# A change to a kernel

A Trainium2 kernel in raw Bass. Each change is traced through the code before it is run; then its result is given, and at the end why.

## The inputs

From the reference program:

~~~python
D_MODEL = 1024
BATCH = 1
SEQ = 256
DEPTH = 2
CHUNK = 64
N_MIXERS = 2
GLA_HEADS = 4
GLA_DK = D_MODEL // 2
GLA_DV = D_MODEL
GLA_DK_HEAD = GLA_DK // GLA_HEADS
GLA_DV_HEAD = GLA_DV // GLA_HEADS
GLA_GATE_RANK = 16
GLA_GATE_TAU = 16.0
GLA_IN_WIDTH = 2 * GLA_DK + 2 * GLA_DV + GLA_GATE_RANK
ATT_HEADS = 16
ATT_HEAD_DIM = D_MODEL // ATT_HEADS
LEFT_CHUNKS = 8
BAND = (LEFT_CHUNKS + 1) * CHUNK
MAX_REL = 128
N_REL = 2 * MAX_REL + 1
D_FF = 4 * D_MODEL
DEEPNORM_ALPHA = (2.0 * DEPTH) ** 0.25
DEEPNORM_BETA = (8.0 * DEPTH) ** -0.25
LN_EPS = 1e-5
RMS_EPS = 1e-6
NEG_INF = -1e30
N_GLA_LAYERS = (DEPTH + 1) // 2
N_ATT_LAYERS = DEPTH // 2
DEPTH_2 = 1
POOL_WIDTH = D_MODEL // 2
POOL_GROUPS = 4
POOL_GROUP_DIM = POOL_WIDTH // POOL_GROUPS
POOL_WINDOWS = (2, 4, 8, 16)
N_HEADS = 8
HEAD_DIM = 64
ATTN_WIDTH = N_HEADS * HEAD_DIM
ROT_DIM = HEAD_DIM // 4
ROPE_THETA = 500000.0
IDX_HEADS = 8
IDX_DIM = 64
TOPK_MAX = 256
Q_BLOCK = 128
N_BRANCH = 2
D_FF_2 = 2816
def setup_inputs(seed=0):
    out = dict(first_inputs(seed))
    for name, value in second_inputs(seed + 1).items():
        if name != "x":
            out[name + "_2"] = value
    return out
def setup_inputs(seed=0):
    import zlib
    import numpy as np
    out = dict(_drawn_inputs(seed))
    spreads = {}
    factors = {'gla_b_gk': 4.377,
     'gla_g_norm': 6.865,
     'att_b_in': 4.776,
     'att_rel_bias': 4.151,
     'conv_b_2': 4.264}
    for name, (base, spread) in spreads.items():
        noise = np.random.default_rng([zlib.crc32(name.encode()), seed]).standard_normal(out[name].shape)
        drawn = base * np.exp(spread * noise) if base else spread * noise
        out[name] = __import__('jax').numpy.asarray(drawn.astype(out[name].dtype))
    for name, factor in factors.items():
        out[name] = (out[name] * factor).astype(out[name].dtype)
    return out
~~~

## The kernel

This version passes the check below. Parts that the changes do not touch are left out, as marked.

~~~python
from contextlib import ExitStack
import numpy as np
import concourse.bass as bass
from concourse import mybir
F32 = mybir.dt.float32
F32R = mybir.dt.float32r
I32 = mybir.dt.int32
ACT = mybir.ActivationFunctionType
ALU = mybir.AluOpType
AX = mybir.AxisListType
P = 128
D = 1024
KT = D // P
S = 256
ST = S // P
DEPTH = 2
CHUNK = 64
NCH = S // CHUNK
GLA_H, GLA_DK, GLA_DV, GLA_RANK = 4, 128, 256, 16
ATT_H, HD = 16, 64
MAX_REL = 128
D_FF = 4096
ALPHA = (2.0 * DEPTH) ** 0.25
LN_EPS, RMS_EPS = 1e-5, 1e-6
# ... lines 25 to 27 left out
ATT2_H = 8
# ... lines 29 to 34 left out
CW = 2048
N_RAW, N_SPLIT, N_ADA_RING = 4, 2, 3
ADA_COLS = 6 * D
ADA_CHUNKS = KT * ADA_COLS // CW
# ... lines 39 to 52 left out
VEC = {}
_at = 0
for _name, _n in VEC_PARTS:
    VEC[_name] = _at
    _at += _n
N_VEC = _at
class Tok:
    def __init__(self, sem, base, loop=None, step=None):
        self.sem, self.base, self.loop, self.step = sem, base, loop, step
    def value(self, loop, i):
        if self.loop is None:
            return self.base
        step = self.step if self.step is not None else self.loop.per.get(self.sem, 0)
        if self.loop is loop:
            return self.base + step * i
        return self.base + step * (self.loop.n - 1)
# ... lines 69 to 82 left out
class Queues:
# ... lines 84 to 86 left out
        self.done = {k: sem(f"{k}_done") for k in self.items}
        self.count = {}
        self.loop = None
# ... lines 90 to 94 left out
        self.count[s] = self.count.get(s, 0) + by
        return Tok(s, self.count[s], self.loop)
    def add(self, engine, make, waits, inc=None, by=1):
        flat = []
        def spread(ws):
            for w in ws:
                if isinstance(w, (list, tuple)):
                    spread(w)
                elif w is not None:
                    flat.append(w)
        spread(waits)
        s = self.done[engine] if inc is True else inc
        tok = self.token(s, by) if s is not None else None
        self.items[engine].append((make, flat, s, by, self.loop))
        return tok
    def pe(self, make, *waits, inc=None):
        return self.add("pe", make, waits, inc)
    def act(self, make, *waits, inc=True):
        return self.add("act", make, waits, inc)
    def dve(self, make, *waits, inc=True):
        return self.add("dve", make, waits, inc)
    def pool(self, make, *waits, inc=True):
        return self.add("pool", make, waits, inc)
    def repeat(self, n, body):
        loop = Loop(n)
        marks = {k: len(v) for k, v in self.items.items()}
        self.loop = loop
        body(loop)
        self.loop = None
        for s, per in loop.per.items():
            self.count[s] += per * (n - 1)
        for k, v in self.items.items():
            inside = v[marks[k]:]
            if inside:
                v[marks[k]:] = [(loop, inside)]
    def emit(self, name, e):
        seen = {}
        def wait(w, loop):
# ... lines 133 to 137 left out
            if seen.get(id(w.sem), 0) < v:
# ... lines 139 to 158 left out
def build(nc, weights, ada, vecs, x_in, w_gk2, rel_bias, pool_w, rope, pool_count, out):
    with ExitStack() as ctx:
        def sb(name, shape, dt=F32):
            return ctx.enter_context(nc.sbuf_tensor(name, shape, dt))
        def sem(name):
            return ctx.enter_context(nc.semaphore(name))
# ... lines 165 to 167 left out
        ada_raw = [sb(f"ada_raw{i}", [P, CW]) for i in range(N_ADA_RING)]
        raw_full = [sem(f"raw_full{i}") for i in range(N_RAW)]
        hi_full = [sem(f"hi_full{i}") for i in range(N_SPLIT)]
        lo_full = [sem(f"lo_full{i}") for i in range(N_SPLIT)]
        chunk_done = sem("chunk_done")
        ada_full = [sem(f"ada_full{i}") for i in range(N_ADA_RING)]
        ada_used = sem("ada_used")
        bank_free = [sem(f"bank_free{i}") for i in range(2)]
        vec_in, x_arrived, w2_in = sem("vec_in"), sem("x_arrived"), sem("w2_in")
# ... lines 177 to 180 left out
        res = sb("res", [P, KT, S])
        dev = sb("dev", [P, KT, S])
        act_hi = sb("act_hi", [P, KT, S], F32R)
        act_lo = sb("act_lo", [P, KT, S], F32R)
        vec = sb("vec", [P, N_VEC])
        mods = [sb(f"mods{i}", [P, 48]) for i in range(DEPTH)]
        norm_scale = sb("norm_scale", [P, 2, KT])
        gate1 = sb("gate1", [P, KT])
# ... lines 189 to 196 stand in the diff
        arena_at = nc.sbuf_base
# ... lines 198 to 207 left out
        ps = ctx.enter_context(nc.psum_tensor("ps", [P, 8, 512], F32))
# ... lines 209 to 215 stand in the diff
            return vec[:, VEC[name] + n:VEC[name] + n + 1]
# ... lines 217 to 254 left out
        def products(hi, lo, wide, nk, outs, m_hi, m_lo, k0=0, ready=None, fresh=True, token_major=False):
# ... lines 256 to 275 left out
        def project(evac, act_k=KT, ready=None, wide=256, token_major=False, cols=None, m=None, nk=KT):
# ... lines 277 to 289 left out
            done = chunk_products(j, products(hi, lo, wide, nk, outs, hi_m, lo_m, ready=ready,
                                              token_major=token_major), waits=[free])
            evac(work[b].rearrange("p (n t) -> p n t", n=2), done, bank_free[b])
            return done
        def accumulate(outs, m, nk=KT, wide=256, waits=(), ready=None):
            j, hi, lo = next_chunk()
            return chunk_products(j, products(hi, lo, wide, nk, outs, *m, ready=ready), waits=waits)
        def y_tiles(first, n):
            return [(y_acc[:, first + i, :], 2 + (first + i) // 2) for i in range(n)]
        ada_state = {"n": 0}
        def ada_chunk(extra=()):
# ... lines 301 to 311 left out
            else:
                t = q.add("dve", lambda e: e.scalar_tensor_tensor(out=a, in0=ada_raw[r][:, :], scalar=c_act[:, k:k + 1],
                                                                  in1=a, op0=ALU.mult, op1=ALU.add),
                          [landed, before], ada_used)
            ada_state["tok"] = t
            return t
        def mods_of(layer, g, *waits):
            first = 16 * g
            m_ps = ps[:, 7, 0:16]
            t = None
            for n in range(16):
                t = pe(lambda e, n=n: e.matmul(ps[:, 7, n:n + P], ada_acc[:, (first + n) * P:(first + n + 1) * P],
                                               ones_sq[:, :], start=True, stop=True, skip_group_check=True),
                       *((ada_state["tok"], ada_state.get("mods"), consts, waits) if n == 0 else ()),
                       inc=True if n == 15 else None)
            b = VEC["b_ada"] + 48 * layer + first
            ada_state["mods"] = dve(lambda e: e.tensor_tensor(mods[layer][:, first:first + 16], m_ps,
                                                              vec[:, b:b + 16], ALU.add), t)
            ada_state["summed"] = t
            return ada_state["mods"]
        def mod(layer, which, n=None):
            if n is None:
                return mods[layer][:, which * KT:(which + 1) * KT]
            return mods[layer][:, which * KT + n:which * KT + n + 1]
        def queue_ada_loads():
            for n in range(N_ADA_RING):
                q.add("pool", lambda e, n=n: e.dma_start(ada_raw[n][:, :], ada[n]), [], ada_full[n], 16)
            total = DEPTH * ADA_CHUNKS
            def body(loop):
                for u in range(N_ADA_RING):
                    n = N_ADA_RING + u
                    q.add("pool", lambda e, u=u: e.dma_start(
                        ada_raw[u][:, :], ada[bass.ds(loop.i * N_ADA_RING + N_ADA_RING + u, 1), :, :].squeeze(0)),
# ... lines 345 to 355 stand in the diff
        consts = consts[-1]
# ... lines 357 to 360 left out
        g_sg = ar("sg", [P, KT, S])
# ... lines 362 to 387 left out
        t = pool(lambda e: e.affine_select(out=bwd_v, in_=bwd_v, compare_op=ALU.is_gt, fill=0.0, base=0,
                                           pattern=[[0, ST], [-1, P]], channel_multiplier=1))
        pool(lambda e: e.memset(fwd_v[0:CHUNK, :, CHUNK:P], 0.0), t)
        gla_consts = pool(lambda e: e.memset(bwd_v[CHUNK:P, :, 0:CHUNK], 0.0), t)
        queue_ada_loads()
        def queue_weight_loads():
            j = 0
            while j < len(SIZES):
                run = 1
# ... lines 397 to 399 left out
                if run >= 2:
                    j0 = j
                    def body(loop):
                        for u in range(4):
                            jj = j0 + u
                            size = SIZES[jj]
                            freed = Tok(lo_full[jj % 2], (jj - 4) // 2 + 1, q.loop, 2)
                            q.add("sp", lambda e, jj=jj, size=size: e.dma_start(
                                weight_raw[jj % 4][:, 0:size],
                                weights[bass.ds(loop.i * 4 + jj, 1), :, 0:size].squeeze(0)),
                                [freed], raw_full[jj % 4], 16)
                    q.repeat(run, body)
# ... lines 412 to 418 stand in the diff
                    j += 1
        queue_weight_loads()
# ... lines 421 to 433 stand in the diff
                    t = pe(lambda e, k=k: e.matmul(mean_ps, ones_d[:, :], dev[:, k, :], start=(k == 0),
# ... lines 435 to 437 left out
                cent = []
# ... lines 439 to 442 left out
            else:
                cent = [z_toks[2 * h:2 * h + 2] for h in range(4)]
            sq_t = []
# ... lines 446 to 471 stand in the diff
                        op0=ALU.mult, op1=ALU.add), y_done, x_toks[k], *free_dev))
            return out_t
        state = {}
        def layer_norm_stage(idx, y_done, gate_t, sc, sh, next_vec_t):
# ... lines 476 to 479 left out
            if sc is not None:
# ... lines 481 to 484 left out
                t2 = dve(lambda e: e.tensor_tensor(norm_scale[:, 1, :], norm_scale[:, 1, :], sh, ALU.add), t1)
# ... lines 486 to 529 stand in the diff
                                                       ALU.mult), t)
        for _ in range(KT):
            ada_chunk()
        for j in range(N_SPLIT):
# ... lines 534 to 545 stand in the diff
        project(evac_gk, wide=P, ready=ready)
# ... lines 547 to 554 left out
        gate_read = zt[-1]
# ... lines 556 to 573 left out
        def evac_to(dst, eng, scale=1.0, key=None):
            def evac(b, done, s):
                box.setdefault(key, []).append(
                    q.add("act", lambda e: e.activation(dst, b, ACT.Copy, scale=scale), [done], s) if eng == "act"
                    else q.add("dve", lambda e: e.tensor_scalar(dst, b, scale, None, ALU.mult), [done], s))
# ... lines 579 to 597 left out
        a_ps = ps[:, 2, :].rearrange("p (a t) -> p a t", a=4)
# ... lines 599 to 605 stand in the diff
            prev = gh.get(h - 1)
            for t in range(ST):
                c = slice(t * P, (t + 1) * P)
                pe(lambda e, t=t, c=c: e.matmul(a_ps[:, t, :], g_kn[:, h, c], g_q[:, h, c], start=True, stop=True,
                                                skip_group_check=True), kn_t, qf_t, gate_read, prev and prev["a"])
# ... lines 611 to 634 left out
        def gla_out(h):
# ... lines 636 to 644 left out
            for v in range(2):
                for c in range(1, NCH):
                    o_mm = pe(lambda e, v=v, c=c: e.matmul(
                        o_ps[:, v, c * CHUNK:(c + 1) * CHUNK], g_st[:, c - 1, v * P:(v + 1) * P],
# ... lines 649 to 671 stand in the diff
        for h in range(GLA_H):
            gla_scores(h)
            project(evac_g(h))
# ... lines 675 to 688 stand in the diff
            for n in range(KT // tiles):
                done = accumulate(y_tiles(n * tiles, tiles), m or (act_hi, act_lo), nk=nk, wide=wide,
                                  waits=waits if n == 0 else (), ready=ready if n == 0 else None)
                if ada_n:
# ... lines 693 to 701 stand in the diff
        def up_down(tag, ready, y_read, n_blocks, n_tiles, evac_up, buffers, in_loop=None, after_first=None, after_loop=None):
# ... lines 703 to 707 left out
                def evac(b, done, s):
                    buf[("split", p)] = evac_up(block, p, b, done, s, buf[("y", p)], buf[("split", p)])
# ... lines 710 to 751 left out
        def mlp(tag, ready, y_read, in_loop=None, after_first=None, after_loop=None):
# ... lines 753 to 771 left out
        def ada_step(k, k_col, g, extra):
            n = ada_state["n"]
            a = ada_acc[:, g * CW:(g + 1) * CW]
            landed = Tok(ada_full[n % N_ADA_RING], (n // N_ADA_RING + 1) * 16, q.loop, 16 if q.loop else None)
            ada_state["n"] += 1
            r = n % N_ADA_RING
            if k == 0:
                return q.add("dve", lambda e: e.tensor_scalar(a, ada_raw[r][:, :], c_act[:, 0:1], None, ALU.mult),
                             [landed, extra], ada_used)
            return q.add("dve", lambda e: e.scalar_tensor_tensor(out=a, in0=ada_raw[r][:, :], scalar=k_col(), in1=a,
                                                                 op0=ALU.mult, op1=ALU.add), [landed, extra], ada_used)
        def gate_plus_one(layer, which):
            return dve(lambda e: e.tensor_scalar(gate1[:, :], mod(layer, which), 1.0, None, ALU.add),
                       ada_state["mods"], state.get("z"))
        state["arena_free"] = everything()
        gt = gate_plus_one(0, 2)
        ready = layer_norm_stage(0, y_done, gt, mod(0, 4), mod(0, 3), ada_state["mods"])
# ... lines 789 to 802 left out
        y_done = mlp("mlp0", ready, state["z"], ada_loop, ada_first, ada_last)
# ... lines 804 to 808 left out
        ready = layer_norm_stage(1, y_done, gt, mod(1, 1), mod(1, 0), ada_state["mods"])
# ... lines 810 to 843 left out
            def turn(h):
                s, pp = s_sb[h % 2], pt_ps[h % 2]
                old = h_of.get(h - 2, {})
                for a in range(3):
                    t = pe(lambda e, a=a: e.matmul(pp[:, a, :], s[:, a * P:(a + 1) * P], ident[:, :], is_transpose=True,
                                                   start=True, stop=True, skip_group_check=True),
                           h_of[h]["scaled"], old.get("pt"), free, inc=True if a == 2 else None)
                h_of[h]["turned"] = t
                h_of[h]["pt"] = act(lambda e: e.activation(pt_sb[h % n_pt], pp, ACT.Copy), t,
                                    h_of.get(h - n_pt, {}).get("pv"), free)
# ... lines 854 to 877 left out
        arena_free = state["arena_free"]
        masked = []
        box = {}
# ... lines 881 to 887 left out
            def evac(b, done, s):
                t = act(lambda e: e.activation(dst[:, first % KT, :], b[:, 0, :], ACT.Identity,
                                               bias=v_of("att_b", first)), done, arena_free)
                t2 = q.add("act", lambda e: e.activation(dst[:, first % KT + 1, :], b[:, 1, :], ACT.Identity,
                                                         bias=v_of("att_b", first + 1)), [done, arena_free], s)
                box.setdefault("qk", []).extend([t, t2])
# ... lines 894 to 906 left out
        scores, turn, values = attention("att", at_q, at_k, at_v, ATT_H, bias1, out_tile1, at_s,
                                         [x[:, :, :] for x in at_pt], at_st, [arena_free, state["ps_free"]])
# ... lines 909 to 934 left out
        y_done = out_projection(att_ready, waits=[fr])
# ... lines 936 to 939 left out
        ready = layer_norm_stage(2, y_done, gt, mod(1, 4), mod(1, 3), ada_state["mods"])
        y_done = mlp("mlp1", ready, state["z"])
# ... lines 942 to 945 left out
        ready, _ = rms_stage("norm_mix", z)
        ar = Arena("mix")
        arena_free = state["arena_free"]
# ... lines 949 to 954 left out
        m_up = ar("up", [P, 4, S])
        m_ik = ar("ik", [P, S])
        m_iw = ar("iw", [P, ST, IDX_H])
        m_q, m_k = ar("q", [P, 4, S]), ar("k", [P, 4, S])
        m_v = ar("v", [P, ST, 512])
# ... lines 960 to 975 left out
        box = {}
        j, hi, lo = next_chunk()
# ... lines 978 to 998 left out
        done = chunk_products(j, groups, waits=[Tok(bank_free[b], w // 2)])
# ... lines 1000 to 1003 left out
        def rope_tiles(x, n, tok):
            rp = ps[:, 7, 0:n * S].rearrange("p (a t) -> p a t", a=n)
            mm = pe(lambda e: e.matmul(rp, rot_t, x, start=True, stop=True, skip_group_check=True), tok, t_tab,
                    rope_state["free"], inc=True)
            a, b = rope_tmp[0][:, 0:n, :], rope_tmp[1][:, 0:n, :]
            cb, sbb = (v.unsqueeze(1).broadcast_to([P, n, S]) for v in (cos_t, sin_t))
            t1 = dve(lambda e: e.tensor_tensor(a, x, cb, ALU.mult), tok, t_tab, rope_state["free"])
            t2 = dve(lambda e: e.tensor_tensor(b, rp, sbb, ALU.mult), mm)
            t3 = dve(lambda e: e.tensor_tensor(x, a, b, ALU.add), t1, t2)
            rope_state["free"] = [t3]
            return t3
        def evac_plain(dst, first, key, n=2):
            def evac(b, done, s):
                box.setdefault(key, []).append(q.add("act", lambda e: e.activation(
                    dst[:, first:first + n, :], b[:, 0:n, :], ACT.Copy), [done, arena_free], s))
            return evac
        background = []
        def drip(n):
            for _ in range(min(n, len(background))):
                background.pop(0)()
# ... lines 1024 to 1058 left out
        for a, cols, n in ((0, slice(0, P), P), (1, slice(P, 3 * P), S)):
# ... lines 1060 to 1076 left out
        q_t = [rope_tiles(m_q[:, 0:2, :], 2, box["q"][0])]
        drip(6)
# ... lines 1079 to 1109 stand in the diff
                           h)]
        scores, turn, values = attention(
# ... lines 1112 to 1114 left out
        def pool_group(g, first_tok):
# ... lines 1116 to 1126 left out
            t2 = dve(lambda e: e.tensor_tensor(u[:, 0:16], o[:, 0:16], u[:, 0:16], ALU.subtract), t1)
# ... lines 1128 to 1135 stand in the diff
        mix_ready, pool_mm = [], []
        for half in range(2):
# ... lines 1138 to 1147 left out
            for i in range(2):
                g = 2 * half + i
                h = rounded[i]
                t1 = dve(lambda e, g=g, i=i, mp=mp: e.tensor_scalar(rstd[:, :], mp[:, i, :], v_of("pool_scale", g), None,
                                                                    ALU.mult), rounded, prev_t)
# ... lines 1153 to 1171 stand in the diff
                done = accumulate(y_tiles(4 * n, 4), m, nk=4, wide=512, waits=waits if n == 0 else (),
# ... lines 1173 to 1179 left out
        in_done = Tok(chunk_done, stream["j"] - 4)
# ... lines 1181 to 1189 left out
        y_done = out_projection(merged_ready, waits=[prod2])
# ... lines 1191 to 1194 left out
        ready, _ = rms_stage("norm_ffn", [[z[k], keep[k]] for k in range(KT)])
        ar = Arena("conv")
        cv = [ar(f"cv{i}", [P, 2, S]) for i in range(2)]
        sig = [ar(f"sig{i}", [P, S]) for i in range(2)]
        hid_hi = [ar(f"hi{i}", [P, 1, S], F32R) for i in range(2)]
        hid_lo = [ar(f"lo{i}", [P, 1, S], F32R) for i in range(2)]
        arena_free = state["arena_free"]
        def evac_conv(block, p, b, done, s, y_tok, split_tok):
# ... lines 1203 to 1213 left out
            a = dve(lambda e: e.scalar_tensor_tensor(
                out=cv[p][:, 0, 2:S], in0=b[:, 0, 0:S - 2], scalar=col("conv_w", 0, 0), in1=cv[p][:, 0, 2:S],
                op0=ALU.mult, op1=ALU.add), t1[0])
# ... lines 1217 to 1225 stand in the diff
            return dve(lambda e: e.tensor_tensor(hid_lo[p][:, 0, :], cv[p][:, 0, :], hid_hi[p][:, 0, :].bitcast(F32),
                                                 ALU.subtract), h, t, y_tok)
        y_done = up_down("conv", ready, z, FT2, 1, evac_conv, (hid_hi, hid_lo))
        z = residual([y_done], None, [[k] for k in keep], 1.0, state["dev_free"])
        _, xs = rms_stage("norm_final", z, next_u=False)
# ... lines 1231 to 1251 left out
def _tiles(w, c0, n, k0=0, nk=KT):
    return w[k0 * P:(k0 + nk) * P, c0:c0 + n].reshape(nk, P, n).transpose(1, 0, 2).reshape(P, nk * n)
def _weights(a):
    parts = []
# ... lines 1256 to 1263 left out
        up = [_tiles(w1, 256 * i, 256) for i in range(n)]
# ... lines 1265 to 1273 left out
    w = a["w_in_2"][0]
# ... lines 1275 to 1283 stand in the diff
    w = a["w_up_2"][0]
    up = [_tiles(np.concatenate([w[:, f * P:(f + 1) * P], w[:, D_FF2 + f * P:D_FF2 + (f + 1) * P]], 1), 0, 256)
# ... lines 1286 to 1323 left out
    vec = np.concatenate([
        _cols(a["c"][0]), _cols(a["b_ada"]), _cols(a["ln_g"]), _cols(a["ln_b"]), _cols(a["gla_b_gk"][0]),
        _cols(a["gla_g_norm"][0]), _cols(a["att_b_in"][0]), _cols(a["pool_scale_2"][0]), _cols(a["norm_mix_g_2"][0]),
        _cols(a["norm_ffn_g_2"][0]), _cols(a["conv_b_2"][0]), _cols(a["conv_w_2"][0]), _cols(a["norm_final_g_2"])], 1)
    key, query = np.arange(S)[None, :], P + np.arange(P)[:, None]
    rel = np.clip(query - key, -MAX_REL, MAX_REL) + MAX_REL
    count = np.zeros((P, 4, 16), np.float32)
# ... lines 1331 to 1346 left out
~~~

## The check

Each version is built for the chip and then run in the instruction-level simulator with its race detector on. The run must end, and the outputs must be finite and agree with the reference within bounds. A version can fail by a data race, a semaphore race, a deadlock, NaN or inf, wrong values, a read of memory that it has not written, or a refusal by the build. The simulator fills memory that was never written with NaN and refuses most reads of bytes that still belong to an earlier tile.

## Change 1, to the kernel above

~~~diff
--- before.py
+++ after.py
@@ -189,8 +189,10 @@
         c_act = sb("c_act", [P, KT])
         ident = sb("ident", [P, P])
         ones_d = sb("ones_d", [P, P])
-        eps = sb("eps", [P, 2])
+        minus_half = sb("minus_half", [P, ST])
+        root = sb("root", [P, 2 * ST])
         rstd = sb("rstd", [P, S])
+        diag = rstd[:, :].rearrange("p (t n) -> p t n", t=ST)
         ones_sq = sb("ones_sq", [P, P])
         square = sb("square", [P, KT, S])
         alpha_ln = sb("alpha_ln", [P, 2, KT])
@@ -209,7 +211,7 @@
         work = [ps[:, b, :] for b in range(2)]
         y_acc = ps[:, 2:6, :].rearrange("p a (b n) -> p (a b) n", b=2)
         mean_ps = ps[:, 6, 0:S]
-        var_ps = ps[:, 7, 0:S]
+        rstd_ps = ps[:, 7, S:2 * S]
         q = Queues(nc, sem)
         pe, act, dve, pool = q.pe, q.act, q.dve, q.pool
         def v_of(name, n=0):
@@ -345,11 +347,10 @@
                         [Tok(ada_used, n - N_ADA_RING + 1, q.loop, N_ADA_RING)], ada_full[u], 16)
             q.repeat(total // N_ADA_RING - 1, body)
         t_vec = q.add("sp", lambda e: e.dma_start(vec[:, :], vecs), [], vec_in, 16)
-        t_load = [t_vec, q.add("sp", lambda e: e.dma_start(res[:, :, :], x_in), [], x_arrived, 16)]
+        t_load = [t_vec, q.add("sp", lambda e: e.dma_start(res[:, :, :], x_in), [Tok(ada_used, 3)], x_arrived, 16)]
         consts = [pool(lambda e: e.memset(ones_sq[:, :], 1.0)),
                   pool(lambda e: e.memset(ones_d[:, :], 1.0 / D)),
-                  pool(lambda e: e.memset(eps[:, 0:1], LN_EPS)),
-                  pool(lambda e: e.memset(eps[:, 1:2], RMS_EPS))]
+                  pool(lambda e: e.memset(minus_half[:, :], -0.5))]
         t = pool(lambda e: e.memset(ident[:, :], 0.0))
         consts.append(pool(lambda e: e.affine_select(out=ident[:, :], in_=ident[:, :], compare_op=ALU.not_equal,
                                                      fill=1.0, base=0, pattern=[[-1, P]], channel_multiplier=1), t))
@@ -412,7 +413,7 @@
                     j += 4 * run
                 else:
                     size = SIZES[j]
-                    freed = Tok(lo_full[j % 2], (j - 4) // 2 + 1) if j >= 4 else Tok(ada_used, 3 + j)
+                    freed = Tok(lo_full[j % 2], (j - 4) // 2 + 1) if j >= 4 else Tok(ada_used, 5 + j)
                     q.add("sp", lambda e, j=j, size=size: e.dma_start(weight_raw[j % 4][:, 0:size],
                                                                       weights[j, :, 0:size]),
                           [freed], raw_full[j % 4], 16)
@@ -421,13 +422,51 @@
         def split_activation(src, n, hi, lo, *waits, free=()):
             h = act(lambda e: e.activation(hi, src, ACT.Copy), *waits, *free)
             return [h, dve(lambda e: e.tensor_tensor(lo, src, hi.bitcast(F32), ALU.subtract), h, *waits, *free)]
-        def modulate(k, src, a, b, tmp, ready, free):
-            h = act(lambda e: e.activation(act_hi[:, k, :], src, ACT.Identity, bias=b, scale=a), ready, *free)
-            t = dve(lambda e: e.tensor_scalar(tmp, src, a, b, ALU.mult, ALU.add), ready, *free)
-            lo = dve(lambda e: e.tensor_tensor(act_lo[:, k, :], tmp, act_hi[:, k, :].bitcast(F32), ALU.subtract),
-                     h, t)
-            return [h, lo]
-        def norm(eps_col, z_toks, centre, layer_vec, x_of, u_of, free):
+        def modulate(src, a, b, tmp, ready):
+            def first(k):
+                scale, bias = a(k), b(k) if b else 0.0
+                how = ACT.Identity if b else ACT.Copy
+                h = act(lambda e: e.activation(act_hi[:, k, :], src(k), how, bias=bias, scale=scale), ready(k))
+                if k % 2:
+                    t = act(lambda e: e.activation(tmp(k), src(k), how, bias=bias, scale=scale), ready(k))
+                elif b:
+                    t = dve(lambda e: e.tensor_scalar(tmp(k), src(k), scale, bias, ALU.mult, ALU.add), ready(k))
+                else:
+                    t = dve(lambda e: e.tensor_scalar(tmp(k), src(k), scale, None, ALU.mult), ready(k))
+                return [h, t]
+            def second(k, ht):
+                return dve(lambda e: e.tensor_tensor(act_lo[:, k, :], tmp(k), act_hi[:, k, :].bitcast(F32),
+                                                     ALU.subtract), ht)
+            return first, second
+        def pipelined(n, first, second, before=None):
+            out, f = [], {}
+            for k in range(n + 1):
+                if k < n:
+                    if before:
+                        before(k)
+                    f[k] = first(k)
+                if k:
+                    out.append([f[k - 1], second(k - 1, f[k - 1])])
+            return out
+        def inverse_root(tiles, toks, count, eps_value, free, bank_free_toks=()):
+            n = len(tiles)
+            for t in range(ST):
+                for k in range(n):
+                    mm = pe(lambda e, k=k, t=t: e.matmul(ps[:, 7, t * P:(t + 1) * P], tiles[k][:, t * P:(t + 1) * P],
+                                                         ones_sq[:, :], start=(k == 0 and t == 0), stop=(k == n - 1),
+                                                         skip_group_check=True),
+                            toks[k] if t == 0 else None, free if k == t == 0 else None,
+                            inc=True if (t, k) == (ST - 1, n - 1) else None)
+            m = dve(lambda e: e.tensor_scalar(root[:, 0:ST], ps[:, 7, 0:ST * P:P], 1.0 / count, eps_value, ALU.mult,
+                                              ALU.add), mm, state.get("root"))
+            p = pool(lambda e: e.tensor_tensor(root[:, 2:2 + ST], root[:, 0:ST], minus_half[:, :], ALU.pow), m, consts)
+            dg = [dve(lambda e, t=t: e.tensor_scalar(diag[:, t, :], ident[:, :], root[:, 2 + t:3 + t], None, ALU.mult),
+                      p, state.get("diag"), state.get("rstd_free")) for t in range(ST)]
+            state["root"] = dg
+            state["diag"] = pe(lambda e: e.matmul(rstd_ps, ones_sq[:, :], rstd[:, :],
+                                                  start=True, stop=True, skip_group_check=True), dg, inc=True)
+            return state["diag"]
+        def norm(eps_value, z_toks, centre, x_of, u_of, free):
             t = None
             if centre:
                 for k in range(KT):
@@ -446,26 +485,31 @@
             for h in range(4):
                 sq_t.append(act(lambda e, h=h: e.activation(square[:, 2 * h:2 * h + 2, :], dev[:, 2 * h:2 * h + 2, :],
                                                             ACT.Square), cent[h], *free))
-            for k in range(KT):
-                t = pe(lambda e, k=k: e.matmul(var_ps, ones_d[:, :], square[:, k, :], start=(k == 0),
-                                               stop=(k == KT - 1), skip_group_check=True), sq_t[k // 2],
-                       *(free if k == 0 else ()), inc=True if k == KT - 1 else None)
-            a = act(lambda e: e.activation(rstd[:, :], var_ps, ACT.Ln, bias=eps[:, eps_col:eps_col + 1]), t, *free)
-            r = act(lambda e: e.activation(rstd[:, :], rstd[:, :], ACT.Exp, scale=-0.5), a)
-            ready, used = [], []
-            for k in range(KT):
-                nt = dve(lambda e, k=k: e.tensor_tensor(dev[:, k, :], dev[:, k, :], rstd[:, :], ALU.mult), r,
-                         sq_t[k // 2], cent[k // 2])
-                ready.append(u_of(k, nt))
-                used.append(nt)
-            xs = [x_of(k, used[k]) for k in range(KT)]
+            r = inverse_root([square[:, k, :] for k in range(KT)], [sq_t[k // 2] for k in range(KT)], D,
+                             eps_value, free)
+            used = {}
+            def before(k):
+                used[k] = dve(lambda e, k=k: e.tensor_tensor(dev[:, k, :], dev[:, k, :], rstd_ps, ALU.mult), r,
+                              sq_t[k // 2], cent[k // 2])
+            if u_of:
+                first, second = u_of(lambda k: used[k])
+                ready = pipelined(KT, first, second, before)
+            else:
+                ready = []
+                for k in range(KT):
+                    before(k)
+            state["rstd_read"] = used[KT - 1]
+            xs = [x_of(k, used[k]) for k in range(KT)] if x_of else []
             return ready, xs
         def residual(y_done, gate, x_toks, scale_x, free_dev):
             out_t = []
             for k in range(KT):
                 if gate is None:
-                    out_t.append(dve(lambda e, k=k: e.tensor_tensor(dev[:, k, :], y_acc[:, k, :], res[:, k, :], ALU.add),
-                                     y_done, x_toks[k], *free_dev))
+                    if k % 2 == 0:
+                        t = dve(lambda e, k=k: e.tensor_tensor(dev[:, k:k + 2, :], y_acc[:, k:k + 2, :],
+                                                               res[:, k:k + 2, :], ALU.add),
+                                y_done, x_toks[k], x_toks[k + 1], *free_dev)
+                    out_t.append(t)
                 else:
                     out_t.append(dve(lambda e, k=k: e.scalar_tensor_tensor(
                         out=dev[:, k, :], in0=y_acc[:, k, :], scalar=gate[:, k:k + 1], in1=res[:, k, :],
@@ -486,44 +530,38 @@
                 t3 = dve(lambda e: e.tensor_scalar(alpha_ln[:, 0, :], lg, ALPHA, None, ALU.mult), *w)
                 t4 = dve(lambda e: e.tensor_scalar(alpha_ln[:, 1, :], lb, ALPHA, None, ALU.mult), *w)
                 vt = [t, t2, t3, t4]
-                def u_of(k, nt):
-                    return modulate(k, dev[:, k, :], norm_scale[:, 0, k:k + 1], norm_scale[:, 1, k:k + 1],
-                                    square[:, k, :], [nt, *vt], [])
+                def u_of(used):
+                    return modulate(lambda k: dev[:, k, :], lambda k: norm_scale[:, 0, k:k + 1],
+                                    lambda k: norm_scale[:, 1, k:k + 1], lambda k: square[:, k, :],
+                                    lambda k: [used(k), vt])
                 def x_of(k, nt):
                     return act(lambda e: e.activation(res[:, k, :], dev[:, k, :], ACT.Identity,
                                                       bias=alpha_ln[:, 1, k:k + 1], scale=alpha_ln[:, 0, k:k + 1]),
                                nt, z[k], *vt)
-                ready, xs = norm(0, z, True, None, x_of, u_of, state["ps_free"])
+                ready, xs = norm(LN_EPS, z, True, x_of, u_of, state["ps_free"])
             else:
                 def x_only(k, nt):
                     return act(lambda e: e.activation(res[:, k, :], dev[:, k, :], ACT.Identity,
                                                       bias=vec[:, b0 + k:b0 + k + 1], scale=vec[:, g0 + k:g0 + k + 1]),
                                nt, z[k])
-                ready, xs = norm(0, z, True, None, x_only, lambda k, nt: None, state["ps_free"])
+                ready, xs = norm(LN_EPS, z, True, x_only, None, state["ps_free"])
             state["x"] = xs
             state["z"] = z
-            state["dev_free"] = xs + [x for r in ready if r for x in r]
+            state["dev_free"] = [xs, ready, state["rstd_read"]]
             state["norm_scale_free"] = state["dev_free"]
             state["ps_free"] = state["dev_free"]
             return ready
         def rms_stage(vname, z, next_u=True):
-            def u_of(k, nt):
-                if not next_u:
-                    return None
-                h = act(lambda e: e.activation(act_hi[:, k, :], dev[:, k, :], ACT.Copy, scale=v_of(vname, k)), nt)
-                t = dve(lambda e: e.tensor_scalar(square[:, k, :], dev[:, k, :], v_of(vname, k), None, ALU.mult), nt)
-                return [h, dve(lambda e: e.tensor_tensor(act_lo[:, k, :], square[:, k, :],
-                                                         act_hi[:, k, :].bitcast(F32), ALU.subtract), h, t)]
+            def u_of(used):
+                return modulate(lambda k: dev[:, k, :], lambda k: v_of(vname, k), None, lambda k: square[:, k, :], used)
             def x_of(k, nt):
-                if next_u:
-                    return None
                 return act(lambda e: e.activation(res[:, k, :], dev[:, k, :], ACT.Copy, scale=v_of(vname, k)), nt)
-            ready, xs = norm(1, z, False, None, x_of, u_of, state["ps_free"])
+            ready, xs = norm(RMS_EPS, z, False, None if next_u else x_of, u_of if next_u else None, state["ps_free"])
             if next_u:
-                state["dev_free"] = [x for r in ready for x in r]
+                state["dev_free"] = [ready, state["rstd_read"]]
                 state["ps_free"] = state["dev_free"]
             return ready, xs
-        e_c = act(lambda e: e.activation(c_act[:, :], vec[:, VEC["c"]:VEC["c"] + KT], ACT.Exp, scale=-1.0), t_load)
+        e_c = act(lambda e: e.activation(c_act[:, :], vec[:, VEC["c"]:VEC["c"] + KT], ACT.Exp, scale=-1.0), t_vec)
         t = dve(lambda e: e.tensor_scalar(c_act[:, :], c_act[:, :], 1.0, None, ALU.add), e_c)
         t = dve(lambda e: e.reciprocal(c_act[:, :], c_act[:, :]), t)
         ada_state["c"] = dve(lambda e: e.tensor_tensor(c_act[:, :], c_act[:, :], vec[:, VEC["c"]:VEC["c"] + KT],
@@ -534,12 +572,13 @@
             split(j)
         mt = mods_of(0, 0)
         t = dve(lambda e: e.tensor_scalar(norm_scale[:, 0, :], mod(0, 1), 1.0, None, ALU.add), mt)
-        ready = [modulate(k, res[:, k, :], norm_scale[:, 0, k:k + 1], mod(0, 0, k), square[:, k, :], [t, t_load], [])
-                 for k in range(KT)]
-        state["x"] = [act(lambda e, k=k: e.activation(res[:, k, :], res[:, k, :], ACT.Copy, scale=ALPHA), *ready[k])
+        first, second = modulate(lambda k: res[:, k, :], lambda k: norm_scale[:, 0, k:k + 1], lambda k: mod(0, 0, k),
+                                 lambda k: square[:, k, :], lambda k: [t, t_load])
+        ready = pipelined(KT, first, second)
+        state["x"] = [act(lambda e, k=k: e.activation(res[:, k, :], res[:, k, :], ACT.Copy, scale=ALPHA), ready[k])
                       for k in range(KT)]
         state["dev_free"], state["ps_free"] = [], []
-        state["norm_scale_free"] = [x for r in ready for x in r]
+        state["norm_scale_free"] = ready
         box = {}
         def evac_gk(b, done, s):
             box["gk"] = q.add("act", lambda e: e.activation(g_gk[:, :], b[:, 0, :], ACT.Copy), [done], s)
@@ -599,7 +638,6 @@
         ket_ps = ps[:, 3, 0:2 * P].rearrange("p (a t) -> p a t", a=2)
         u_ps = ps[:, 4:6, :].rearrange("p a (b n) -> p (a b) n", b=2)
         o_ps = ps[:, 6, :].rearrange("p (v t) -> p v t", v=2)
-        ms_ps = ps[:, 7, 0:S]
         U_AT = (0, 2, 1)
         gh = {}
         def gla_scores(h):
@@ -649,23 +687,18 @@
                         g_q[:, h, c * CHUNK:(c + 1) * CHUNK], start=False, stop=False, skip_group_check=True),
                         gh[h]["st"], inc=True if (v, c) == (1, NCH - 1) else None)
             sq = act(lambda e: e.activation(square[:, 0:2, :], o_ps, ACT.Square), o_mm, prev and prev["ms"],
-                     [x for r in ready for x in r])
-            for v in range(2):
-                ms = pe(lambda e, v=v: e.matmul(ms_ps, ones_d[:, :], square[:, v, :], start=(v == 0), stop=(v == 1),
-                                                skip_group_check=True), sq, prev and prev["r1"], ada_state["mods"],
-                        inc=True if v else None)
-            r = act(lambda e: e.activation(rstd[:, :], ms_ps, ACT.Ln, bias=eps[:, 1:2], scale=float(D // GLA_DV)),
-                    ms, prev and prev["og"])
-            r2 = act(lambda e: e.activation(rstd[:, :], rstd[:, :], ACT.Exp, scale=-0.5), r)
+                     ready)
+            ms = inverse_root([square[:, v, :] for v in range(2)], [sq, sq], GLA_DV, RMS_EPS,
+                              [prev and prev["r1"], ada_state["mods"], gate_read])
+            r1 = act(lambda e: e.activation(rstd[:, :], rstd_ps, ACT.Copy), ms, prev and prev["og"])
             og = dve(lambda e: e.tensor_tensor(dev[:, 2 * h:2 * h + 2, :], o_ps,
-                                               rstd[:, :].unsqueeze(1).broadcast_to([P, 2, S]), ALU.mult), r2)
-            gh[h].update(o_mm=o_mm, ms=ms, r1=r, og=og)
+                                               rstd[:, :].unsqueeze(1).broadcast_to([P, 2, S]), ALU.mult), r1)
+            state["rstd_free"] = og
+            gh[h].update(o_mm=o_mm, ms=ms, r1=r1, og=og)
         def evac_g(n):
             def evac(b, done, s):
                 sg = g_sg[:, 2 * n:2 * n + 2, :]
-                t = act(lambda e: e.activation(sg, b, ACT.Exp, scale=-1.0), done)
-                t = dve(lambda e: e.tensor_scalar(sg, sg, 1.0, None, ALU.add), t)
-                t = dve(lambda e: e.reciprocal(sg, sg), t)
+                t = act(lambda e: e.activation(sg, b, ACT.Sigmoid), done)
                 box.setdefault("sg", []).append(
                     q.add("dve", lambda e: e.tensor_tensor(sg, sg, b, ALU.mult), [t, done], s))
             return evac
@@ -675,14 +708,15 @@
             ada_chunk()
             gla_out(h)
         in_done = Tok(chunk_done, stream["j"])
-        mods_of(0, 1, gh[GLA_H - 1]["r1"])
-        out_ready = []
-        for k in range(KT):
-            h = k // 2
-            t = dve(lambda e, k=k: e.scalar_tensor_tensor(out=dev[:, k, :], in0=dev[:, k, :], scalar=v_of("g_norm", k),
-                                                          in1=g_sg[:, k, :], op0=ALU.mult, op1=ALU.mult),
-                    gh[h]["og"], box["sg"])
-            out_ready.append(split_activation(dev[:, k, :], k, act_hi[:, k, :], act_lo[:, k, :], t, free=[in_done]))
+        def gated(k):
+            return dve(lambda e: e.scalar_tensor_tensor(out=dev[:, k, :], in0=dev[:, k, :], scalar=v_of("g_norm", k),
+                                                        in1=g_sg[:, k, :], op0=ALU.mult, op1=ALU.mult),
+                       gh[k // 2]["og"], box["sg"])
+        def rounded(k):
+            t = gated(k)
+            return [t, act(lambda e: e.activation(act_hi[:, k, :], dev[:, k, :], ACT.Copy), t, in_done)]
+        out_ready = pipelined(KT, rounded, lambda k, ht: dve(lambda e: e.tensor_tensor(
+            act_lo[:, k, :], dev[:, k, :], act_hi[:, k, :].bitcast(F32), ALU.subtract), ht, in_done))
         y_free = [gh[GLA_H - 1]["st"], gh[GLA_H - 1]["a"], gh[GLA_H - 1]["ket"]]
         def out_projection(ready, ada_n=0, m=None, nk=KT, wide=256, waits=()):
             tiles = wide // P
@@ -693,9 +727,10 @@
                     ada_chunk()
             return done
         y_done = out_projection(out_ready, ada_n=1, waits=y_free)
-        mt = mods_of(0, 2)
-        state["dev_free"] = [x for r in out_ready for x in r]
-        state["ps_free"] = [gh[GLA_H - 1]["og"], gh[GLA_H - 1]["r1"], ada_state["mods"], *state["dev_free"]]
+        mods_of(0, 1, gh[GLA_H - 1]["r1"])
+        mods_of(0, 2)
+        state["dev_free"] = out_ready
+        state["ps_free"] = [gh[GLA_H - 1]["og"], gh[GLA_H - 1]["r1"], ada_state["mods"], state["dev_free"]]
         def everything():
             return [Tok(q.done[k], q.count[q.done[k]]) for k in ("act", "dve", "pe", "pool")
                     if q.count.get(q.done[k])] + [Tok(chunk_done, stream["j"])]
@@ -1079,31 +1114,24 @@
         project(evac_plain(m_k, 2, "k"))
         q_t.append(rope_tiles(m_q[:, 2:4, :], 2, box["q"][1]))
         drip(5)
-        for n in range(2):
-            def evac_v2(b, done, s, n=n):
-                box.setdefault("v", []).append(q.add("act", lambda e: e.activation(
-                    m_v[:, :, n * 256:(n + 1) * 256], b, ACT.Copy), [done, arena_free], s))
-            project(evac_v2, token_major=True, cols=256)
-            q_t.append(rope_tiles(m_k[:, 2 * n:2 * n + 2, :], 2, box["k"][n]))
-            drip(6)
-        for n in range(2):
-            project(evac_plain(m_up, 2 * n, "up"))
-            drip(6)
+        gates_t = []
+        gate_free = state["dev_free"]
+        def evac_gate(n):
+            def evac(b, done, s):
+                g = (dev if n < 4 else square)[:, (2 * n) % KT:(2 * n) % KT + 2, :]
+                gates_t.append(q.add("act", lambda e: e.activation(g, b, ACT.Sigmoid), [done, gate_free], s))
+            return evac
+        for n in range(8):
+            project(evac_gate(n))
+            if n < 2:
+                q_t.append(rope_tiles(m_k[:, 2 * n:2 * n + 2, :], 2, box["k"][n]))
+            drip(4)
         drip(99)
         t = dve(lambda e: e.tensor_scalar(m_mask[:, :], m_score[:, :], TAKEN / 2, NEG, ALU.is_gt, ALU.mult),
                 top_state["t"], arena_free)
         mask_t = [pool(lambda e, cols=cols, n=n, a=a: e.affine_select(
             out=m_mask[:, cols], in_=m_mask[:, cols], compare_op=ALU.is_ge, fill=NEG, base=a * P,
             pattern=[[-1, n]], channel_multiplier=1), t) for a, cols, n in ((0, slice(0, P), P), (1, slice(P, 3 * P), S))]
-        gates_t = []
-        gate_free = state["dev_free"]
-        def evac_gate(n):
-            def evac(b, done, s):
-                g = (dev if n < 4 else square)[:, (2 * n) % KT:(2 * n) % KT + 2, :]
-                t = q.add("act", lambda e: e.activation(g, b, ACT.Exp, scale=-1.0), [done, gate_free], s)
-                t = dve(lambda e: e.tensor_scalar(g, g, 1.0, None, ALU.add), t)
-                gates_t.append(dve(lambda e: e.reciprocal(g, g), t))
-            return evac
         def out_tile2(n, o, toks):
             h = act(lambda e: e.activation(m_o_hi[:, n, :], o, ACT.Copy), toks, iq_done, up_done)
             return [h, dve(lambda e: e.tensor_tensor(m_o_lo[:, n, :], o, m_o_hi[:, n, :].bitcast(F32), ALU.subtract),
@@ -1128,8 +1156,10 @@
             t3 = dve(lambda e: e.scalar_tensor_tensor(out=u[:, 16:S], in0=a[:, 16:S], scalar=1.0 / POOL_WINDOWS[g],
                                                       in1=u[:, 16:S], op0=ALU.mult, op1=ALU.subtract), t)
             return [t2, t3]
+        for n in range(2):
+            project(evac_plain(m_up, 2 * n, "up"))
         pool_tmp = ar("pool_tmp", [P, S])
-        pooled, prev_t = [], [box["up"], arena_free]
+        pooled, prev_t = [], [box["up"], arena_free, state["diag"]]
         for g in range(4):
             prev_t = pool_group(g, prev_t)
             pooled.append(prev_t)
@@ -1153,19 +1183,30 @@
                 prev_t = dve(lambda e, g=g: e.tensor_tensor(m_mix_lo[:, g, :], rstd[:, :],
                                                             m_mix_hi[:, g, :].bitcast(F32), ALU.subtract), h, t1, arena_free)
                 mix_ready.append([h, prev_t])
+        state["rstd_free"] = prev_t
         up_done = [pool_mm, [x for r in mix_ready for x in r]]
         att2_ready = []
-        for n in range(8):
+        def keep_tile(t):
+            if t:
+                att2_ready.append(t)
+        for n in range(2):
+            def evac_v2(b, done, s, n=n):
+                box.setdefault("v", []).append(q.add("act", lambda e: e.activation(
+                    m_v[:, :, n * 256:(n + 1) * 256], b, ACT.Copy), [done, arena_free], s))
             if n == 0:
                 scores(0, q_t)
-            if n + 1 < ATT2_H:
-                scores(n + 1, q_t)
-            project(evac_gate(n))
-            turn(n)
-            if n:
-                t = values(n - 1, [box["v"], up_done])
-                att2_ready += [t] if t else []
-        att2_ready.append(values(7, box["v"]))
+            scores(2 * n + 1, q_t)
+            project(evac_v2, token_major=True, cols=256)
+            turn(2 * n)
+            scores(2 * n + 2, q_t)
+            turn(2 * n + 1)
+        for h in range(4, ATT2_H):
+            if h + 1 < ATT2_H:
+                scores(h + 1, q_t)
+            keep_tile(values(h - 4, [box["v"], up_done]))
+            turn(h)
+        for h in range(4, ATT2_H):
+            keep_tile(values(h, box["v"]))
         y_free = everything()
         def accumulate_all(m, ready, waits):
             for n in range(2):
@@ -1217,9 +1258,7 @@
             bb = q.add("dve", lambda e: e.scalar_tensor_tensor(
                 out=cv[p][:, 1, 2:S], in0=b[:, 1, 0:S - 2], scalar=col("conv_w", 1, 0), in1=cv[p][:, 1, 2:S],
                 op0=ALU.mult, op1=ALU.add), [t1[1]], s)
-            ex = act(lambda e: e.activation(sig[p][:, :], cv[p][:, 0, :], ACT.Exp, scale=-1.0), a, split_tok)
-            t = dve(lambda e: e.tensor_scalar(sig[p][:, :], sig[p][:, :], 1.0, None, ALU.add), ex)
-            t = dve(lambda e: e.reciprocal(sig[p][:, :], sig[p][:, :]), t)
+            t = act(lambda e: e.activation(sig[p][:, :], cv[p][:, 0, :], ACT.Sigmoid), a, split_tok)
             t = dve(lambda e: e.tensor_tensor(cv[p][:, 0, :], cv[p][:, 0, :], sig[p][:, :], ALU.mult), t, a)
             t = dve(lambda e: e.tensor_tensor(cv[p][:, 0, :], cv[p][:, 0, :], cv[p][:, 1, :], ALU.mult), t, bb)
             h = act(lambda e: e.activation(hid_hi[p][:, 0, :], cv[p][:, 0, :], ACT.Copy), t, y_tok)
@@ -1275,9 +1314,11 @@
     o_pool, o_q, o_k, o_v, o_iq, o_ik, o_iw, o_g = 0, 512, 1024, 1536, 2048, 2560, 2624, 2632
     ik = w[:, o_ik:o_ik + HD]
     parts.append(_tiles(np.concatenate([ik, ik, w[:, o_iw:o_iw + IDX_H]], 1), 0, 2 * HD + IDX_H))
-    for o in (o_iq, o_q, o_k, o_v, o_pool):
+    for o in (o_iq, o_q, o_k):
         parts += [_tiles(w, o + c, 256) for c in (0, 256)]
     parts += [_tiles(w, o_g + c, 256) for c in range(0, 2 * D, 256)]
+    for o in (o_pool, o_v):
+        parts += [_tiles(w, o + c, 256) for c in (0, 256)]
     for name in ("w_pool_proj_2", "w_attn_proj_2"):
         parts += [_tiles(a[name][0], c, 512, 0, 4) for c in (0, 512)]
     parts += [_tiles(a["w_out_2"][0], c, 256) for c in range(0, D, 256)]
~~~

### Trace

1. The diff in order.
 - Constants: `eps` is replaced by `minus_half` [P,2] and `root` [P,4]; `diag` is a view of `rstd`.
 - PSUM: `var_ps` goes, and `rstd_ps` becomes columns 256..511 of bank 7.
 - Loads: `x_in` waits for `ada_used` 3; the first weights wait for 5+j instead of 3+j.
 - Helpers: `modulate` is restructured, and `pipelined` and `inverse_root` are new. `inverse_root` uses PE on bank 7, DVE on `root`, Pool for `pow`, DVE for `diag`, then PE into `rstd_ps`.
 - `norm`, the layer norm stage and `rms_stage` use these helpers and nested token lists.
 - `gla_out` calls `inverse_root`; `evac_g`, the gates and the conv use `ACT.Sigmoid`.
 - `mods_of(0, 1, ...)` moves after the out projection.
 - The mix stage reorders gates, `up`, `v` and the weights.

2. Loads at the start. Does `x_in` waiting for `ada_used` 3 close a cycle? `e_c` now waits for `t_vec` alone, so `c_act` does not need `res`. The first ada chunks need only `ada_full` and `c_act`, and `vec` precedes `x_in` on SP. `for _ in range(KT): ada_chunk()` gives 8 increments; the weights ask for 5, 6, 7, 8 at j = 0..3. All are met, so the start runs.

3. `inverse_root` in PSUM. For t=0,k=0 `start` is true and clears the bank's bits. For t=1,k=0 it is false, but the Trainium skill's PSUM page says a matmul without the first flag overwrites where the bit is clear, so columns 128..255 begin fresh. The last matmul, with `start=True`, goes to columns 256..511 after `dg`, which follows `p`, which follows `m`, the reader of columns 0 and 128. Flags clear bits, not data. The values hold: each column of the first product is the sum of squares per token on the partitions, and ones times a diagonal spreads the root over all partitions.

4. `root` and `diag`. `m` waits for the previous `dg`; that `dg` waited for the previous `p`, so both halves of `root` are free. `diag` waits for `state.get("diag")`, the PE reader of `rstd`, and for `rstd_free`, set to `og` in `gla_out`. `minus_half` is written before `consts[-1]`, whose count on the Pool semaphore includes every earlier Pool increment. No unwritten bytes are read there.

5. Which engine runs `p`, and what stands in front of it? The new line is `p = pool(lambda e: e.tensor_tensor(root[:, 2:2 + ST], ... ALU.pow), m, consts)`. `Queues.pool` calls `self.add("pool", ...)`, which appends to `self.items["pool"]`. The ada loads also use `q.add("pool", lambda e, ...: e.dma_start(...))`, hence the same list. `queue_ada_loads()` is called right after `gla_consts`, before any GLA work is queued, and no hunk moves it.

6. The loads by hand. `ADA_CHUNKS = KT * ADA_COLS // CW` = 8*6144/2048 = 24, and total = 2*24 = 48. Three loads go out without a wait; the loop then runs 48/3 - 1 = 15 trips of three. The wait is `Tok(ada_used, n - N_ADA_RING + 1, q.loop, N_ADA_RING)` with n = 3+u, so its value is u + 1 + 3*i. First trip: 1, 2, 3. With i=7: 22, 23, 24. Last trip, i=14: 43, 44, 45. `repeat` replaces the queued items by one `(loop, inside)` entry at that place in the Pool list, so anything queued later on Pool stands behind the whole loop. The DMA page of the Trainium skill states that DMA engines do not wait on semaphores; the issuing sequencer does. Pool therefore stops inside this loop until `ada_used` reaches 45.

7. How far can `ada_used` get before the first `p` is needed? Eight chunks come at the start, and `mods_of(0, 0)` reads group 0. In the head loop an `ada_chunk()` stands before `gla_out(h)`. The out projection with `ada_n=1` adds more before `mods_of(0, 2)`. One layer needs 24, three groups of eight; the remaining layer's chunks go through `ada_step` and the `ada_loop`, `ada_first`, `ada_last` arguments of mlp0. The exact split lies in left-out lines. Still, the printed order puts the last chunks of layer 0 in the out projection, after all heads, so `gla_out(0)` has fewer than 24 behind it, well short of 45.

8. Is there another route forward? `gla_out(0)` queues `m` on DVE, `p` on Pool, then `dg` on DVE waiting for `p`. Every printed ada step that raises `ada_used` is a DVE item; those beyond `gla_out(0)` stand after `dg` in the DVE list. The PSUM page says the VectorE queue is strict FIFO. So DVE waits at `dg` for `p`; Pool waits in the load loop for `ada_used`; `ada_used` waits for DVE items behind `dg`. For example, with 11 chunks consumed, Pool stands at the wait for 12 (i=3, u=2), since u+1+3i = 12.

9. Did the removed code avoid this? The old `gla_out` used PE and ACT for `Ln` and `Exp`, and DVE for the product. The printed Pool items before mlp0 are memsets and selects queued ahead of the loads. So the Pool wait inside GLA arrives with this change.

10. The other places. `mods_of(0, 1)` writes columns 0..142 of bank 7, and waits for the last head's `r1`, the ACT reader of `rstd_ps`; the bank is ordered. Weight parts put iq, q, k, gates, pool, v in that order, matching the code's projections: q and k, eight gates, two `m_up`, two `evac_v2`. `Sigmoid` is a listed activation. The nested lists are flattened by `spread`. For `pow` on GpSimd, the Trainium skill does not say whether it is accepted; operands are in SBUF, [P,2], same partitions.

11. Weighing. The cycle Pool load loop → `ada_used` → DVE behind `dg` → `p` behind the load loop holds on every schedule, because each engine takes its own list in order. It is met at the first GLA head, before the later stages. A build refusal of `pow` remains only a possibility. The forecast is a deadlock.

Verdict before the run: it deadlocks (chance of passing: 4 in 100).

### Result

The version deadlocked.

~~~text
DeadlockException: Deadlock detected!
simulate(): machine quiescent with 13 timeline(s) still parked — deadlock:
  Core 0: DVE waits for PL, PL waits for DVE.
  The program has branches, so an instruction said to be still to come may never run.
  Core 0: DVE is stuck at I-7464 (TensorScalarPtr, kernel.py:463): pool_done (Sem129) is 15 and must be >= 16. PL I-9393 (TensorTensor, kernel.py:462) would add 1, but comes 5 instructions after I-9570, where PL is stuck; 30 more instructions would add to it.
  Core 0: PL is stuck at I-9570 (FusedRegOps, just before kernel.py:345): ada_used (Sem112) is 17 and must be >= 18. DVE I-7484 (TensorScalarPtr, kernel.py:315) would add 1, but comes 12 inst
~~~

## Trying a fix

Steps 5 to 8 found this: DVE's `dg` needs `pool_done` 16 from `p`, Pool waits for `ada_used` 18 (i=5, u=2), and DVE's next `ada_chunk` stands behind `dg`; the message then breaks off. The root must leave Pool: `reciprocal`, then `Sqrt`, mends every caller without re-queuing loads.

~~~diff
--- before.py
+++ after.py
@@ -190,5 +190,4 @@
         ident = sb("ident", [P, P])
         ones_d = sb("ones_d", [P, P])
-        minus_half = sb("minus_half", [P, ST])
         root = sb("root", [P, 2 * ST])
         rstd = sb("rstd", [P, S])
@@ -350,6 +349,5 @@
         t_load = [t_vec, q.add("sp", lambda e: e.dma_start(res[:, :, :], x_in), [Tok(ada_used, 3)], x_arrived, 16)]
         consts = [pool(lambda e: e.memset(ones_sq[:, :], 1.0)),
-                  pool(lambda e: e.memset(ones_d[:, :], 1.0 / D)),
-                  pool(lambda e: e.memset(minus_half[:, :], -0.5))]
+                  pool(lambda e: e.memset(ones_d[:, :], 1.0 / D))]
         t = pool(lambda e: e.memset(ident[:, :], 0.0))
         consts.append(pool(lambda e: e.affine_select(out=ident[:, :], in_=ident[:, :], compare_op=ALU.not_equal,
@@ -460,5 +458,6 @@
             m = dve(lambda e: e.tensor_scalar(root[:, 0:ST], ps[:, 7, 0:ST * P:P], 1.0 / count, eps_value, ALU.mult,
                                               ALU.add), mm, state.get("root"))
-            p = pool(lambda e: e.tensor_tensor(root[:, 2:2 + ST], root[:, 0:ST], minus_half[:, :], ALU.pow), m, consts)
+            inv = dve(lambda e: e.reciprocal(root[:, 0:ST], root[:, 0:ST]), m, consts)
+            p = act(lambda e: e.activation(root[:, 2:2 + ST], root[:, 0:ST], ACT.Sqrt), inv)
             dg = [dve(lambda e, t=t: e.tensor_scalar(diag[:, t, :], ident[:, :], root[:, 2 + t:3 + t], None, ALU.mult),
                       p, state.get("diag"), state.get("rstd_free")) for t in range(ST)]
~~~

The root now waits only for DVE and ACT items queued earlier in program order, so `dg` no longer depends on a Pool item behind the load loop. `m` still waits for the previous `dg`, which protects both halves of `root`; `consts` still precedes the read of `ident`. The risks are the accuracy of `Sqrt` and a second fault in the reordered mix stage that the deadlock hid. Neither has a visible sign in the printed lines. Chance of passing: 80 in 100.

The patched version passed the check.

The run confirms that the cycle is gone and that the values hold with `Sqrt`; the patched version was not run on a chip. The patch cures the fault and gives up `pow` on Pool, with `minus_half`. The Pool load loop stays, so other Pool compute needed before its last wait could meet it again. The forecast's "waits only for DVE and ACT items" is false: `inv` also waits for `consts`, a Pool select queued ahead of the loads, and `m` for PE. Its "must leave Pool" is too strong: a `p` placed in Pool's list ahead of the load waits that need it would break this cycle too.

## Why change 1 failed

The deciding rule is that each engine takes its own list in order, so an item behind a wait cannot help to satisfy it. It comes from the code and the message. Before the change, the printed code had no Pool compute that DVE needs between the load loop and the last ada steps. By steps 6 and 8, VectorE's queue is strict FIFO and a DMA's semaphore wait is held by the issuing sequencer, so a chip would likely hang too; not run.

The trace in hindsight. Step 8 decided it, on the list order of steps 5 and 6, which hold. Step 8's example, with 11 chunks consumed, was illustrative; the run stood at 17, on the same `u` = 2. Step 7's "fewer than 24" holds too. Steps 7 and 8 rest partly on left-out lines, namely the split of the chunks; step 9 covers printed Pool items only. On step 10's doubt over `pow` on GpSimd, the failing version was built and reached the simulator with that line in it, but stopped before the first `pow` ran. The patched version has no `pow`, so the runs say nothing of its values.

To carry over. When compute is queued on an engine behind items that wait, such as a stream of loads, check whether any of those waits needs work that itself waits, directly or through other engines, for the new result.
